# A change to a kernel

A Trainium2 kernel in raw Bass. Each change is traced through the code before it is run; then its result is given, and at the end why.

## The inputs

From the reference program:

~~~python
D_MODEL = 1024
BATCH = 1
SEQ = 512
DEPTH = 1
N_META = 16
CONV_DIM = 512
CONV_WIDTH = 31
RET_HEADS = 4
RET_DK = 128
RET_DV = 256
RET_CHUNK = 128
ROPE_BASE = 10000.0
PEER_HEADS = 8
PEER_NKEYS = 128
PEER_NEXPERTS = PEER_NKEYS * PEER_NKEYS
PEER_DKEY = 256
PEER_TOPK = 16
PEER_BLOCK = 256
EPS = 1e-6
QK_W = RET_HEADS * RET_DK
V_W = RET_HEADS * RET_DV
IN_COLS = 2 * CONV_DIM + 2 * QK_W + 2 * V_W + 2 * D_MODEL
SPLIT_POINTS = (
    CONV_DIM,
    2 * CONV_DIM,
    2 * CONV_DIM + QK_W,
    2 * CONV_DIM + 2 * QK_W,
    2 * CONV_DIM + 2 * QK_W + V_W,
    2 * CONV_DIM + 2 * QK_W + 2 * V_W,
    2 * CONV_DIM + 2 * QK_W + 2 * V_W + D_MODEL,
)
kernel_name = "hybrid_conv_retention_peer_block"
_drawn_inputs = setup_inputs
def setup_inputs(seed: int = 0) -> dict:
    key = jax.random.key(seed)
    ks = jax.random.split(key, 20)
    f32 = jnp.float32
    nrm = lambda k, shape, s: jax.random.normal(k, shape, f32) * s
    return {
        "x": nrm(ks[0], (BATCH, SEQ, D_MODEL), 1.0),
        "meta_tokens": nrm(ks[1], (N_META, D_MODEL), 1.0),
        "norm_mix_g": 1.0 + nrm(ks[2], (DEPTH, D_MODEL), 0.01),
        "w_in": nrm(ks[3], (DEPTH, D_MODEL, IN_COLS), D_MODEL ** -0.5),
        "conv_dw_w": nrm(ks[4], (DEPTH, CONV_WIDTH, CONV_DIM), CONV_WIDTH ** -0.5),
        "conv_dw_b": nrm(ks[5], (DEPTH, CONV_DIM), 0.01),
        "conv_ln_g": 1.0 + nrm(ks[6], (DEPTH, CONV_DIM), 0.01),
        "conv_ln_b": nrm(ks[7], (DEPTH, CONV_DIM), 0.01),
        "conv_proj_w": nrm(ks[8], (DEPTH, CONV_DIM, D_MODEL), CONV_DIM ** -0.5),
        "ret_proj_w": nrm(ks[9], (DEPTH, V_W, D_MODEL), V_W ** -0.5),
        "w_out": nrm(ks[10], (DEPTH, D_MODEL, D_MODEL), D_MODEL ** -0.5),
        "norm_ffn_g": 1.0 + nrm(ks[11], (DEPTH, D_MODEL), 0.01),
        "peer_w_q": nrm(ks[12], (DEPTH, D_MODEL, PEER_HEADS * PEER_DKEY), D_MODEL ** -0.5),
        "peer_sub_keys": nrm(ks[13], (DEPTH, PEER_HEADS, 2, PEER_NKEYS, PEER_DKEY // 2), (PEER_DKEY // 2) ** -0.5),
        "peer_u": nrm(ks[14], (DEPTH, PEER_NEXPERTS, D_MODEL), D_MODEL ** -0.5),
        "peer_v": nrm(ks[15], (DEPTH, PEER_NEXPERTS, D_MODEL), 0.5),
        "norm_final_g": 1.0 + nrm(ks[16], (D_MODEL,), 0.01),
    }
def setup_inputs(seed=0):
    import zlib
    import numpy as np
    out = dict(_drawn_inputs(seed))
    spreads = {}
    factors = {'conv_dw_b': 7.789,
     'conv_ln_g': 53.616,
     'conv_ln_b': 56.031,
     'norm_final_g': 187.903,
     'norm_mix_g': 8.53,
     'norm_ffn_g': 21.161}
    for name, (base, spread) in spreads.items():
        noise = np.random.default_rng([zlib.crc32(name.encode()), seed]).standard_normal(out[name].shape)
        drawn = base * np.exp(spread * noise) if base else spread * noise
        out[name] = __import__('jax').numpy.asarray(drawn.astype(out[name].dtype))
    for name, factor in factors.items():
        out[name] = (out[name] * factor).astype(out[name].dtype)
    return out
~~~

## The kernel

This version passes the check below. Parts that the changes do not touch are left out, as marked.

~~~python
from contextlib import ExitStack
import numpy as np
import concourse.bass as bass
from concourse import mybir
P = 128
D = 1024
T = 512
META = 16
L = META + T
NT = T // P
KD = D // P
CONV = 512
TAPS = 31
CT = CONV // P
HEADS = 4
DV = 256
PAD = TAPS - 1 - META
N = 512
HALF = L // 2
PH = 8
NK = 128
TOP = 16
GROUPS = NT * PH
SLOTS = 8
BANKS = 8
EPS = 1e-6
LOWEST = -3.4e38
f32 = mybir.dt.float32
bf16 = mybir.dt.bfloat16
u32 = mybir.dt.uint32
# ... lines 31 to 37 stand in the diff
    units += [("q", h, 0, "dve") for h in range(HEADS)]
    units += [("k", h, i, "dve") for h in range(HEADS) for i in range(2)]
    units += [("v", n, t, "act") for n in range(2) for t in range(NT + 1)]
    units += [("g", n, t, "dve") for n in range(2) for t in range(NT)]
    for h in range(HEADS + 1):
        if h < HEADS:
            units += [("sc", h, j, "dve") for j in range(NT + 1)]
        if h > 0:
            units += [("pv", h - 1, i, "dve") for i in range(NT)]
    units += [("gc", 0, t, "act") for t in range(NT)]
    units += [("mean", 0, 0, "dve")]
    units += [("gc", 1, t, "act") for t in range(NT)]
    units += [("gr", 0, t, "act") for t in range(NT)]
# ... lines 51 to 78 stand in the diff
    ctx = ExitStack()
    with ctx:
        def sem(name):
            return ctx.enter_context(nc.semaphore(name))
        words = {}
        total = 0
        def region(name, size):
            nonlocal total
            words[name] = (total, size)
            total += size
# ... lines 89 to 97 left out
        region("W", WSLOTS * KD * N)
        region("XN2", NT * D)
        region("MT", D)
# ... lines 101 to 107 stand in the diff
        assert total * 4 <= 212800, total * 4
        arena = ctx.enter_context(nc.sbuf_tensor("arena", [P, total], f32))
        def view(name, offset=0, size=None):
# ... lines 111 to 122 stand in the diff
        v_meta = view("V", NT * D, D)
        q_t = view("R1", 0, HEADS * T).rearrange("p (h t) -> p h t", h=HEADS)
        k_t = view("R1", HEADS * T, HEADS * L).rearrange("p (h t) -> p h t", h=HEADS)
# ... lines 126 to 129 left out
        big_b = view("R1", 0, NT * D).rearrange("p (t d) -> p t d", t=NT)
        big_c = view("R1", NT * D, NT * D).rearrange("p (t d) -> p t d", t=NT)
        hb = view("LTB", 0, CT * (PAD + L)).rearrange("p (c t) -> p c t", c=CT)
        oT = view("LTB").rearrange("p (k t) -> p k t", k=KD)
# ... lines 134 to 144 stand in the diff
        stat, eps = view("SMALL", 4 * 34, 60), view("SMALL", 4 * 34 + 60, 1)
        q_top = view("TMP", 0, 2 * N).rearrange("p (b n) -> p b n", b=2)
        ring0 = words["BIGA"][0]
        u_ring = arena[:, ring0:ring0 + SLOTS * D].rearrange("p (s d) -> p s d", s=SLOTS)
        v_ring = arena[:, ring0 + SLOTS * D:ring0 + 2 * SLOTS * D].rearrange("p (s d) -> p s d", s=SLOTS)
        diag = arena[:, ring0 + 2 * SLOTS * D:ring0 + 2 * SLOTS * D + SLOTS * P].rearrange("p (s n) -> p s n", s=SLOTS)
        x_cur = view("G1")
        junk = view("MT", 0, N).bitcast(bf16)
        small, used = {}, 0
# ... lines 154 to 157 left out
        for name, size in (("pair", 2 * NK), ("rest", NK), ("vals", 2 * TOP), ("keyf", 2 * TOP), ("top", TOP),
                           ("posf", 2 * TOP), ("chosen", 2 * TOP), ("act", TOP), ("arg", TOP), ("th", TOP),
                           ("gate", TOP), ("w", 2 * TOP), ("soft", 8), ("iota", TOP)):
# ... lines 161 to 167 stand in the diff
        tmp_wide = view("TMP", 0, 2 * N)
        final_sq = junk
        little("expd", TOP)
        gate_exp = small["expd"]
# ... lines 172 to 178 left out
        banks = [ctx.enter_context(nc.psum_tensor(f"bank{i}", [P, N], f32))[:, :] for i in range(BANKS)]
# ... lines 180 to 183 left out
        key_in = [sem(f"key_in{i}") for i in range(2)]
        unit_done = sem("unit_done")
        emptied = {"act": sem("act_emptied"), "dve": sem("dve_emptied")}
# ... lines 187 to 193 left out
        conv_done, centered, squared, scaled, conv_sig, conv_act = (
            sem(n) for n in ("conv_done", "centered", "squared", "scaled", "conv_sig", "conv_act"))
        merged, h_ready, h_ssq, xn2_ready = (sem(n) for n in ("merged", "h_ready", "h_ssq", "xn2_ready"))
        x_again = sem("x_again")
        scores_ready = sem("scores_ready")
        top_ready, soft_ready = sem("top_ready"), sem("soft_ready")
        idx_ready, arg_ready, tanh_ready, w_ready = (sem(n) for n in ("idx_ready", "arg_ready", "tanh_ready", "w_ready"))
        u_in = [sem(f"u_in{i}") for i in range(SLOTS)]
        v_in = [sem(f"v_in{i}") for i in range(SLOTS)]
# ... lines 203 to 227 stand in the diff
        def _(sp):
            sp.dma_start(meta_t[0:META, :], meta).then_inc(x_in, 16)
            sp.dma_start(X, x.rearrange("(t p) d -> p t d", p=P)).then_inc(x_in, 16)
# ... lines 231 to 237 stand in the diff
                dst = W[:, c % WSLOTS, :]
                if name == "conv":
                    dst, src = dst.rearrange("p (k n) -> p k n", k=CT), src
                else:
                    dst, src = dst.rearrange("p (k n) -> p k n", k=KD), src[:, n * N:(n + 1) * N]
                sp.dma_start(dst, src.rearrange("(k p) n -> p k n", p=P)).then_inc(w_in_slot[c % WSLOTS], 16)
            load_chunk(0)
            for dst, src in ((cosv, cosine), (sinv, sine), (dk, decay), (cw, conv_w), (cb, conv_b), (lg, ln_g), (lb, ln_b)):
# ... lines 246 to 263 stand in the diff
                sp.wait_ge(y_out, t + 1)
                sp.dma_start(out[t * P:(t + 1) * P, :], xn2[:, t, :]).then_inc(stored, 16)
            sp.wait_ge(stored, 16 * NT)
# ... lines 267 to 277 stand in the diff
                return last
            def transpose_tile(stage, t, src):
                for half in range(2):
                    bank = open_bank(stage, t, half)
                    for i in range(4):
                        k = 4 * half + i
                        last = nc.tensor.transpose(bank[:, i * P:(i + 1) * P], src[:, k * P:(k + 1) * P], ident)
                    last.then_inc(unit_done, 1)
            def channels_first(stage, n, cuts):
                w = wait_chunk(pe, "in", n)
                for m in range(4):
# ... lines 289 to 296 stand in the diff
                    kd = len(lhs)
                    cols = slice(0, N) if cut is None else cut
                    product(bank[0:lhs[0].shape[1], :], [(lhs[k], w[:, k, cols]) for k in range(kd)]).then_inc(unit_done, 1)
# ... lines 300 to 305 left out
            for k in range(KD):
                last = nc.tensor.transpose(bank[:, k * META:(k + 1) * META], meta_t[0:META, k * P:(k + 1) * P], ident[0:META, 0:META])
# ... lines 308 to 339 left out
            tokens_first("gc", 0, "in", 8, x_tile, range(NT))
            pe.wait_ge(conv_done, CT)
            bank = open_bank("mean", 0)
            product(bank, [(ones, cv[:, c, :]) for c in range(CT)]).then_inc(unit_done, 1)
            tokens_first("gc", 1, "in", 9, x_tile, range(NT))
            tokens_first("gr", 0, "in", 10, x_tile, range(NT))
            pe.wait_ge(squared, CT)
            bank = open_bank("var", 0)
            product(bank, [(ones, squares[:, c, :]) for c in range(CT)]).then_inc(unit_done, 1)
            tokens_first("gr", 1, "in", 11, x_tile, range(NT))
            pe.wait_ge(og_done, HEADS * NT)
# ... lines 351 to 402 stand in the diff
            act.wait_ge(x_in, 32)
            roots = [0]
            def rms(src, junk, at, count, ready, rows=P):
                roots[0] += 1
                column = stat[0:rows, at:at + 1]
                A(junk, src, ACT.Square, accum_out=column).then_inc(act_step, 1)
                act.wait_ge(act_step, roots[0])
                A(column, column, ACT.Sqrt, scale=1.0 / count, bias=eps[0:rows, :]).then_inc(ready, 1)
# ... lines 411 to 414 left out
            def empty(stage, i, j, dst, shape=None, func=ACT.Copy):
                bank = wait_unit(act, stage, i, j)
                src = bank[0:dst.shape[0], :] if shape is None else shape(bank)
                A(dst, src, func).then_inc(emptied["act"], 1)
# ... lines 419 to 459 left out
            A(tmp[:, 0, :], tmp[:, 0, :], ACT.Sqrt).then_inc(root_ready, 1)
            for c in range(CT):
                act.wait_ge(scaled, c + 1)
                A(squares[:, c, :], cv[:, c, :], ACT.Sigmoid, scale=lg[:, c:c + 1], bias=lb[:, c:c + 1]).then_inc(conv_sig, 1)
            for t in range(NT):
                empty("gr", 1, t, big_c[:, t, N:D], None, ACT.Sigmoid)
# ... lines 466 to 507 stand in the diff
        @block.vector
        def _(dve):
            TT, TS, STT = nc.vector.tensor_tensor, nc.vector.tensor_scalar, nc.vector.scalar_tensor_tensor
            steps = [0]
            def link(ins):
                steps[0] += 1
                ins.then_inc(dve_step, 1)
                dve.wait_ge(dve_step, steps[0])
# ... lines 516 to 598 left out
            TS(tmp[:, 0, :], bank, EPS, None, ALU.add).then_inc(emptied["dve"], 1)
            dve.wait_ge(root_ready, 1)
            link(nc.vector.reciprocal(tmp[:, 1, :], tmp[:, 0, :]))
            for c in range(CT):
                dve.wait_ge(squared, c + 1)
                TT(cv[:, c, :], cv[:, c, :], tmp[:, 1, :], ALU.mult).then_inc(scaled, 1)
            for c in range(CT):
# ... lines 606 to 638 stand in the diff
                    src = pair[:, side * NK:(side + 1) * NK]
                    v8 = [vals[:, side * TOP + 8 * i:side * TOP + 8 * i + 8] for i in range(2)]
                    i8 = [ids[:, side * TOP + 8 * i:side * TOP + 8 * i + 8] for i in range(2)]
# ... lines 642 to 670 left out
            chained = [0]
            def chain(ins):
                chained[0] += 1
                ins.then_inc(group_step, 1)
                dve.wait_ge(group_step, chained[0])
            link(nc.vector.memset(scores[:, GROUPS * 2 * NK:(GROUPS + 1) * 2 * NK], 0.0))
            nc.vector.memset(small["gate"], 0.0).then_inc(u_used, SLOTS)
            dve.sem_inc(v_used, SLOTS)
# ... lines 679 to 715 stand in the diff
                link(nc.vector.reciprocal(stat[:, 40 + t:41 + t], stat[:, 40 + t:41 + t]))
                STT(xn2[:, t, :], X[:, t, :], stat[:, 40 + t:41 + t], x_cur, ALU.mult, ALU.mult).then_inc(y_out, 1)
        @block.gpsimd
# ... lines 719 to 725 stand in the diff
                    for table, ring, arrived, used in ((peer_u, u_ring, u_in, u_used), (peer_v, v_ring, v_in, v_used)):
                        for k in range(TOP):
                            pool.wait_ge(used, group * TOP + (i * TOP + k + 1))
                            pool.sem_inc(slots_found, 1)
                            pool.indirect_dma_start(ring[:, k % SLOTS, :], None, table,
                                                    bass.IndirectOffsetOnAxis(experts[:, i * TOP + k:i * TOP + k + 1], 0)).then_inc(arrived[k % SLOTS], 16)
_NAMES = ["x", "meta", "w_in", "conv_w", "conv_b", "ln_g", "ln_b", "conv_proj", "ret_proj", "w_out", "mix_g", "ffn_g",
          "final_g", "peer_wq", "keys", "peer_u", "peer_v", "cosine", "sine", "decay", "identity"]
def _tables():
    half = P // 2
# ... lines 736 to 743 left out
def kernel(x, meta_tokens, norm_mix_g, w_in, conv_dw_w, conv_dw_b, conv_ln_g, conv_ln_b, conv_proj_w, ret_proj_w,
# ... lines 745 to 761 left out
    for name in _NAMES:
        arrays[f"in_{name}"] = np.ascontiguousarray(given[name])
        args.append(nc.dram_tensor(f"in_{name}", arrays[f"in_{name}"].shape, f32, kind="ExternalInput").ap())
# ... lines 765 to 768 left out
~~~

## The check

Each version is built for the chip and then run in the instruction-level simulator with its race detector on. The run must end, and the outputs must be finite and agree with the reference within bounds. A version can fail by a data race, a semaphore race, a deadlock, NaN or inf, wrong values, a read of memory that it has not written, or a refusal by the build. The simulator fills memory that was never written with NaN and refuses most reads of bytes that still belong to an earlier tile.

## Change 1, to the kernel above

~~~diff
--- before.py
+++ after.py
@@ -31,7 +31,8 @@
 ALU = mybir.AluOpType
 ACT = mybir.ActivationFunctionType
 AX = mybir.AxisListType
-def plan_banks():
+REST = range(1, NT)
+def first_units():
     units = [("xT", 0, 0, "act")] + [("xT", t, i, "act") for t in range(1, NT + 1) for i in range(2)]
     units += [("b", c, i, "act") for c in range(CT) for i in range(2)]
     units += [("a", c, i, "dve") for c in range(CT) for i in range(2)]
@@ -51,28 +52,64 @@
     units += [("var", 0, 0, "dve")]
     units += [("gr", 1, t, "act") for t in range(NT)]
     units += [("oT", t, i, "act") for t in range(NT) for i in range(2)]
-    units += [("cp", n, t, "dve") for n in range(2) for t in range(NT)]
-    units += [("rp", n, t, "dve") for n in range(2) for t in range(NT)]
-    units += [("mT", t, i, "act") for t in range(NT) for i in range(2)]
-    units += [("wo", n, t, "dve") for n in range(2) for t in range(NT)]
-    units += [("zT", t, i, "act") for t in range(NT) for i in range(2)]
+    units += [(stage, n, 0, "dve") for stage in ("cp", "rp") for n in range(2)]
+    units += [("mT", 0, i, "act") for i in range(2)]
+    units += [("wo", n, 0, "dve") for n in range(2)]
+    units += [("zT", 0, i, "act") for i in range(2)]
+    for c in range(5):
+        if c < 4:
+            units += [("wq0", c, 0, "act")]
+        if c > 0:
+            units += [("s0", c - 1, 0, "act")]
+    return units
+def background():
+    units = [("cp", n, t, "dve", 3.4) for t in REST for n in range(2)]
+    units += [("rp", n, t, "dve", 6.8) for t in REST for n in range(2)]
+    units += [("mT", t, i, "act", 0.3) for t in REST for i in range(2)]
+    units += [("wo", n, t, "dve", 6.8) for t in REST for n in range(2)]
+    units += [("zT", t, i, "act", 0.3) for t in REST for i in range(2)]
     for hp in range(2 * PH + 1):
         if hp < 2 * PH:
-            units += [("wq", hp, 0, "act")]
+            units += [("wq", hp, 0, "act", 5.1)]
         if hp > 0:
-            units += [("s", hp - 1, 0, "act")]
-    at, nth, count = {}, [], {"act": 0, "dve": 0}
-    for u, (stage, i, j, owner) in enumerate(units):
+            units += [("s", hp - 1, 0, "act", 0.7)]
+    whole = sum(u[4] for u in units)
+    ahead = 20.4
+    at, steps = 0.0, []
+    for stage, i, j, owner, cost in units:
+        at += cost
+        place = int(max(0.0, at - ahead) / (whole - ahead) * 108)
+        if at <= ahead:
+            place = -1
+        steps.append((place, "unit", stage, i, j, owner))
+        if stage == "wo" and i == 1:
+            steps += [(place + 1, "act", "rms", j, 0, None), (place + 2, "dve", "norm", j, 0, None)]
+    return sorted(steps, key=lambda step: step[0])
+def plan_banks():
+    plan, holder, count, turn = {}, {}, {"act": 0, "dve": 0}, 0
+    rest = [step[2:6] for step in background() if step[1] == "unit"]
+    for n, (stage, i, j, owner) in enumerate(first_units() + rest):
+        beside = n >= len(first_units())
+        if beside and n == len(first_units()):
+            turn = 0
+        bank = 2 + turn % (BANKS - 2) if beside else turn % BANKS
+        turn += 1
         count[owner] += 1
-        at[stage, i, j] = u
-        nth.append((owner, count[owner]))
-    return at, nth
+        plan[stage, i, j] = (n, bank, holder.get(bank), (owner, count[owner]))
+        holder[bank] = (stage, i, j)
+        if n == len(first_units()) - 1:
+            plan["before the sum"] = [holder[0], holder[1]]
+    return plan
 def weight_chunks():
-    order = [("in", n) for n in (1, 0, 2, 3, 4, 5, 6, 7, 8, 9, 10, 11)]
-    return order + [("conv", 0), ("ret", 0), ("ret", 1), ("out", 0), ("out", 1)] + [("q", n) for n in range(4)]
+    order = [("in", n, 0) for n in (1, 0, 2, 3, 4, 5, 6, 7, 8, 9, 10, 11)]
+    for turn in range(2):
+        order += [("conv", 0, turn), ("ret", 0, turn), ("ret", 1, turn), ("out", 0, turn), ("out", 1, turn)]
+        order += [("q", n, turn) for n in range(4)]
+    return order
 def block_kernel(nc, x, meta, w_in, conv_w, conv_b, ln_g, ln_b, conv_proj, ret_proj, w_out, mix_g,
                  ffn_g, final_g, peer_wq, keys, peer_u, peer_v, cosine, sine, decay, identity, out):
-    at, nth = plan_banks()
+    plan = plan_banks()
+    steps_beside = background()
     chunks = weight_chunks()
     chunk_at = {c: n for n, c in enumerate(chunks)}
     WSLOTS = 2
@@ -101,7 +138,7 @@
         region("G1", D)
         region("G2", D)
         region("TMP", 4 * N)
-        region("KEY", 2 * NK)
+        region("KEY", 2 * 4 * NK)
         region("IDENT", P)
         region("ONES", 2 * P)
         region("SMALL", 4 * 34 + 64)
@@ -111,12 +148,16 @@
             start, full = words[name]
             return arena[:, start + offset:start + offset + (full - offset if size is None else size)]
         xT = view("LTA").rearrange("p (k t) -> p k t", k=KD)
-        mT = view("LTA", 0, KD * T).rearrange("p (k t) -> p k t", k=KD)
-        cv = view("CV").rearrange("p (c t) -> p c t", c=CT)
+        squares = view("CV").rearrange("p (c t) -> p c t", c=CT)
         dk = view("DK").rearrange("p (h t) -> p h t", h=HEADS)
         start_s = words["LTA"][0]
         scores = arena[:, start_s:start_s + (GROUPS + 1) * 2 * NK]
         scores_t = scores[:, 0:GROUPS * 2 * NK].rearrange("p (t s k) -> p t s k", t=NT, s=2 * PH)
+        rest_at = start_s + PH * 2 * NK
+        rest_b = arena[:, rest_at:rest_at + 3 * D].rearrange("p (t d) -> p t d", t=3)
+        rest_c = arena[:, rest_at + 3 * D:rest_at + 6 * D].rearrange("p (t d) -> p t d", t=3)
+        m_rest = arena[:, rest_at + 3 * D:rest_at + 6 * D].rearrange("p (k t) -> p k t", k=KD)
+        m_first = view("V", 0, D).rearrange("p (k t) -> p k t", k=KD)
         X = view("X").rearrange("p (t d) -> p t d", t=NT)
         big_a = view("BIGA").rearrange("p (t d) -> p t d", t=NT)
         v_x = view("V", 0, NT * D).rearrange("p (t d) -> p t d", t=NT)
@@ -134,11 +175,11 @@
         W = view("W").rearrange("p (w n) -> p w n", w=WSLOTS)
         xn2 = view("XN2").rearrange("p (t d) -> p t d", t=NT)
         cosv, sinv = view("XN2", 0, L), view("XN2", L, L)
-        squares = view("XN2", 2 * L, CT * T).rearrange("p (c t) -> p c t", c=CT)
+        cv = view("XN2", 2 * L, CT * T).rearrange("p (c t) -> p c t", c=CT)
         meta_t = view("MT")
         g1, g2 = view("G1"), view("G2")
         tmp = view("TMP").rearrange("p (b n) -> p b n", b=4)
-        key_t = view("KEY").rearrange("p (b n) -> p b n", b=2)
+        key_t = view("KEY").rearrange("p (b s n) -> p b s n", b=2, s=4)
         ident, ones = view("IDENT"), view("ONES", 0, P)
         cw = view("SMALL", 0, CT * TAPS).rearrange("p (c w) -> p c w", c=CT)
         cb, lg, lb = (view("SMALL", CT * TAPS + i * CT, CT) for i in range(3))
@@ -161,7 +202,8 @@
             little(name, size)
         pair_scores = view("MT", N, TOP * TOP)
         hot = view("MT", N + TOP * TOP, TOP * TOP)
-        rest2 = view("G2", 0, TOP * TOP)
+        rest2 = hot
+        junk_beside = arena[:, words["R1"][0] + 7 * D:words["R1"][0] + 7 * D + N].bitcast(bf16)
         zeros = view("ONES", P, P)
         soft, weights = small["soft"], small["w"]
         X_flat, xn2_flat = view("X"), view("XN2")
@@ -203,25 +245,27 @@
         u_used, v_used = sem("u_used"), sem("v_used")
         diag_ready = sem("diag_ready")
         y_done, y_copied = sem("y_done"), sem("y_copied")
-        slots_found = sem("slots_found")
+        slots_found, gates_moved = sem("slots_found"), sem("gates_moved")
         act_step, root_ready = sem("act_step"), sem("root_ready")
         group_step, tile_set, iota_set = sem("group_step"), sem("tile_set"), sem("iota_set")
         fin_ssq, y_out, g_final_in, stored = (sem(n) for n in ("fin_ssq", "y_out", "g_final_in", "stored"))
         block = ctx.enter_context(nc.Block())
         def wait_unit(eng, stage, i, j=0):
-            u = at[stage, i, j]
-            eng.wait_ge(unit_done, u + 1)
-            return banks[u % BANKS]
+            n, bank, _, _ = plan[stage, i, j]
+            eng.wait_ge(unit_done, n + 1)
+            return banks[bank]
         def wait_emptied(eng, stage, i, j=0):
-            owner, n = nth[at[stage, i, j]]
+            owner, n = plan[stage, i, j][3]
             eng.wait_ge(emptied[owner], n)
-        def wait_chunk(eng, name, n):
-            c = chunk_at[name, n]
+        def wait_chunk(eng, name, n, turn=0):
+            c = chunk_at[name, n, turn]
             eng.wait_ge(w_in_slot[c % WSLOTS], 16 * (c // WSLOTS + 1))
             return W[:, c % WSLOTS, :].rearrange("p (k n) -> p k n", k=CT if name == "conv" else KD)
         last_of = dict(zip(chunks, [("b", 3, 1), ("a", 3, 1), ("q", 3, 0), ("k", 3, 1), ("v", 0, NT), ("v", 1, NT),
                                     ("g", 0, 3), ("g", 1, 3), ("gc", 0, 3), ("gc", 1, 3), ("gr", 0, 3), ("gr", 1, 3),
-                                    ("cp", 1, 3), ("rp", 0, 3), ("rp", 1, 3), ("wo", 0, 3), ("wo", 1, 3)]
+                                    ("cp", 1, 0), ("rp", 0, 0), ("rp", 1, 0), ("wo", 0, 0), ("wo", 1, 0)]
+                            + [("wq0", n, 0) for n in range(4)]
+                            + [("cp", 1, 3), ("rp", 0, 3), ("rp", 1, 3), ("wo", 0, 3), ("wo", 1, 3)]
                             + [("wq", 4 * n + 3, 0) for n in range(4)]))
         spans = [(0, HALF), (HALF, L)]
         @block.sync
@@ -231,7 +275,7 @@
             sp.dma_start(g1, mix_g.partition_broadcast(P)).then_inc(gains_in, 16)
             sp.dma_start(ident, identity).then_inc(ident_in, 16)
             def load_chunk(c):
-                name, n = chunks[c]
+                name, n, _ = chunks[c]
                 src = {"in": w_in, "conv": conv_proj, "ret": ret_proj, "out": w_out, "q": peer_wq}[name]
                 if c >= WSLOTS:
                     wait_unit(sp, *last_of[chunks[c - WSLOTS]])
@@ -246,18 +290,16 @@
                 sp.dma_start(dst, src).then_inc(tables_in, 16)
             sp.dma_start(g2, ffn_g.partition_broadcast(P)).then_inc(gains_in, 16)
             for c in range(1, len(chunks)):
-                if chunks[c] == ("out", 0):
+                if chunks[c] == ("out", 0, 0):
                     wait_unit(sp, "xT", NT, 1)
                     sp.dma_start(X, x.rearrange("(t p) d -> p t d", p=P)).then_inc(x_again, 16)
-                if chunks[c][0] == "q":
-                    for hp in range(4 * chunks[c][1], 4 * chunks[c][1] + 4):
-                        if hp >= 2:
-                            wait_unit(sp, "s", hp - 2)
-                        if hp == 4 * chunks[c][1] + 0:
-                            load_chunk(c)
-                        sp.dma_start(key_t[:, hp % 2, :], keys[:, hp, :]).then_inc(key_in[hp % 2], 16)
-                else:
-                    load_chunk(c)
+                load_chunk(c)
+                name, n, turn = chunks[c]
+                if name == "q":
+                    load = 4 * turn + n
+                    if load >= 2:
+                        wait_unit(sp, *[("s0", load - 2), ("s", 4 * (load - 6) + 3)][load >= 6])
+                    sp.dma_start(key_t[:, load % 2, :, :], keys[:, 4 * n:4 * n + 4, :]).then_inc(key_in[load % 2], 16)
             sp.wait_ge(w_ready, GROUPS)
             sp.dma_start(x_cur, final_g.partition_broadcast(P)).then_inc(g_final_in, 16)
             for t in range(NT):
@@ -267,11 +309,10 @@
         @block.tensor
         def _(pe):
             def open_bank(stage, i, j=0):
-                u = at[stage, i, j]
-                if u >= BANKS:
-                    owner, n = nth[u - BANKS]
-                    pe.wait_ge(emptied[owner], n)
-                return banks[u % BANKS]
+                _, bank, before, _ = plan[stage, i, j]
+                if before:
+                    wait_emptied(pe, *before)
+                return banks[bank]
             def product(out_ap, pairs):
                 for n, (lhs, rhs) in enumerate(pairs):
                     last = nc.tensor.matmul(out_ap, lhs, rhs, start=n == 0, stop=n == len(pairs) - 1)
@@ -289,8 +330,8 @@
                     for j, (a, b) in enumerate(cuts):
                         bank = open_bank(stage, m, j)
                         product(bank[:, 0:b - a], [(w[:, k, m * P:(m + 1) * P], xT[:, k, a:b]) for k in range(KD)]).then_inc(unit_done, 1)
-            def tokens_first(stage, i, name, n, lhs_of, tiles, cut=None):
-                w = wait_chunk(pe, name, n)
+            def tokens_first(stage, i, name, n, lhs_of, tiles, cut=None, turn=0):
+                w = wait_chunk(pe, name, n, turn)
                 for t in tiles:
                     bank = open_bank(stage, i, t)
                     lhs = lhs_of(t)
@@ -351,52 +392,96 @@
             for t in range(NT):
                 transpose_tile("oT", t, big_a[:, t, :])
             pe.wait_ge(conv_act, CT)
+            wait_emptied(pe, "oT", NT - 1, 1)
+            def conv_cols(t):
+                return [cv[:, c, t * P:(t + 1) * P] for c in range(CT)]
+            def o_cols(t):
+                return [oT[:, k, t * P:(t + 1) * P] for k in range(KD)]
+            def m_cols(t):
+                return [m_rest[:, k, (t - 1) * P:t * P] if t else m_first[:, k, :] for k in range(KD)]
+            def pe_unit(stage, i, j, turn):
+                if stage == "cp":
+                    tokens_first("cp", i, "conv", 0, conv_cols, [j], slice(i * N, (i + 1) * N), turn)
+                elif stage == "rp":
+                    tokens_first("rp", i, "ret", i, o_cols, [j], None, turn)
+                elif stage == "mT":
+                    if j == 0:
+                        pe.wait_ge(merged, 2 * i + 2)
+                        transpose_tile("mT", i, rest_b[:, i - 1, :] if i else big_b[:, 0, :])
+                elif stage == "wo":
+                    wait_emptied(pe, "mT", j, 1)
+                    tokens_first("wo", i, "out", i, m_cols, [j], None, turn)
+                elif stage == "zT":
+                    if j == 0:
+                        pe.wait_ge(xn2_ready, i + 1)
+                        transpose_tile("zT", i, xn2[:, i, :])
+                elif stage == "wq":
+                    wait_emptied(pe, "zT", NT - 1, 1)
+                    w, m = wait_chunk(pe, "q", i // 4, 1), i % 4
+                    bank = open_bank("wq", i)
+                    product(bank[:, 0:3 * P], [(w[:, k, m * P:(m + 1) * P], oT[:, k, P:T]) for k in range(KD)]).then_inc(unit_done, 1)
+                elif stage == "s":
+                    wait_emptied(pe, "wq", i)
+                    load = 4 + i // 4
+                    pe.wait_ge(key_in[load % 2], 16 * (load // 2 + 1))
+                    bank = open_bank("s", i)
+                    for t in range(3):
+                        last = nc.tensor.matmul(bank[:, t * NK:(t + 1) * NK], q_top[:, i % 2, t * P:(t + 1) * P], key_t[:, load % 2, i % 4, :], start=True, stop=True)
+                    last.then_inc(unit_done, 1)
+            for stage, j in (("cp", 0), ("rp", 0)):
+                for n in range(2):
+                    pe_unit(stage, n, j, 0)
+            pe_unit("mT", 0, 0, 0)
             for n in range(2):
-                tokens_first("cp", n, "conv", 0, lambda t: [cv[:, c, t * P:(t + 1) * P] for c in range(CT)], range(NT), slice(n * N, (n + 1) * N))
-            wait_emptied(pe, "oT", NT - 1, 1)
-            for n in range(2):
-                tokens_first("rp", n, "ret", n, lambda t: [oT[:, k, t * P:(t + 1) * P] for k in range(KD)], range(NT))
-            for t in range(NT):
-                pe.wait_ge(merged, NT + t + 1)
-                transpose_tile("mT", t, big_b[:, t, :])
-            wait_emptied(pe, "mT", NT - 1, 1)
-            for n in range(2):
-                tokens_first("wo", n, "out", n, lambda t: [mT[:, k, t * P:(t + 1) * P] for k in range(KD)], range(NT))
-            for t in range(NT):
-                pe.wait_ge(xn2_ready, t + 1)
-                transpose_tile("zT", t, xn2[:, t, :])
-            wait_emptied(pe, "zT", NT - 1, 1)
-            for hp in range(2 * PH + 1):
-                if hp < 2 * PH:
-                    w = wait_chunk(pe, "q", hp // 4)
-                    m = hp % 4
-                    bank = open_bank("wq", hp)
-                    product(bank, [(w[:, k, m * P:(m + 1) * P], oT[:, k, :]) for k in range(KD)]).then_inc(unit_done, 1)
-                if hp > 0:
-                    g = hp - 1
-                    wait_emptied(pe, "wq", g)
+                pe_unit("wo", n, 0, 0)
+            pe_unit("zT", 0, 0, 0)
+            wait_emptied(pe, "zT", 0, 1)
+            for c in range(5):
+                if c < 4:
+                    w = wait_chunk(pe, "q", c)
+                    bank = open_bank("wq0", c)
+                    for m in range(4):
+                        last = product(bank[:, m * P:(m + 1) * P], [(w[:, k, m * P:(m + 1) * P], oT[:, k, 0:P]) for k in range(KD)])
+                    last.then_inc(unit_done, 1)
+                if c > 0:
+                    g = c - 1
+                    wait_emptied(pe, "wq0", g)
                     pe.wait_ge(key_in[g % 2], 16 * (g // 2 + 1))
-                    bank = open_bank("s", g)
-                    for t in range(NT):
-                        last = nc.tensor.matmul(bank[:, t * NK:(t + 1) * NK], q_top[:, g % 2, t * P:(t + 1) * P], key_t[:, g % 2, :], start=True, stop=True)
+                    bank = open_bank("s0", g)
+                    for m in range(4):
+                        last = nc.tensor.matmul(bank[:, m * NK:(m + 1) * NK], q_top[:, g % 2, m * P:(m + 1) * P], key_t[:, g % 2, m, :], start=True, stop=True)
                     last.then_inc(unit_done, 1)
             y = [banks[0], banks[1]]
-            wait_emptied(pe, "s", 2 * PH - 1)
-            with pe.Fori(0, NT) as t:
+            for before in plan["before the sum"]:
+                wait_emptied(pe, *before)
+            def open_sum(t):
                 pe.wait_ge(y_copied, t * 2 + 1)
                 for n in range(2):
                     nc.tensor.matmul(y[n], ident, X_flat[:, bass.ds(t * D + n * N, N)], start=True, stop=False)
-                with pe.Fori(0, PH // 2) as half:
-                    group = t * PH + half * 2
-                    for k in range(2 * TOP):
-                        pe.wait_ge(diag_ready, group * TOP + (k + 1))
-                        pe.wait_ge(v_in[k % SLOTS], group * (16 * TOP // SLOTS) + 16 * (k // SLOTS + 1))
-                        for n in range(2):
-                            last = nc.tensor.matmul(y[n], diag[:, k % SLOTS, :], v_ring[:, k % SLOTS, n * N:(n + 1) * N], start=False, stop=False)
-                        last.then_inc(v_used, 1)
+            def add_row(group, k):
+                pe.wait_ge(diag_ready, group * TOP + (k + 1))
+                pe.wait_ge(v_in[k % SLOTS], group * (16 * TOP // SLOTS) + 16 * (k // SLOTS + 1))
+                for n in range(2):
+                    last = nc.tensor.matmul(y[n], diag[:, k % SLOTS, :], v_ring[:, k % SLOTS, n * N:(n + 1) * N], start=False, stop=False)
+                last.then_inc(v_used, 1)
+            def close_sum():
                 for n in range(2):
                     last = nc.tensor.matmul(y[n][:, 0:2], zeros, zeros[:, 0:2], start=False, stop=True)
                 last.then_inc(y_done, 1)
+            open_sum(0)
+            for place in range(-1, PH * TOP):
+                if place >= 0:
+                    add_row(place // TOP, place % TOP)
+                for at, kind, stage, i, j, _ in steps_beside:
+                    if at == place and kind == "unit":
+                        pe_unit(stage, i, j, 1)
+            close_sum()
+            with pe.Fori(1, NT) as t:
+                open_sum(t)
+                with pe.Fori(0, PH // 2) as half:
+                    for k in range(2 * TOP):
+                        add_row(t * PH + half * 2, k)
+                close_sum()
         @block.scalar
         def _(act):
             A = nc.scalar.activation
@@ -466,42 +551,73 @@
             for t in range(NT):
                 for i in range(2):
                     empty("oT", t, i, oT[:, 4 * i:4 * i + 4, t * P:(t + 1) * P], four)
-            for t in range(NT):
-                for i in range(2):
-                    empty("mT", t, i, mT[:, 4 * i:4 * i + 4, t * P:(t + 1) * P], four)
-            for t in range(NT):
-                act.wait_ge(h_ready, NT + t + 1)
-                rms(X[:, t, :], tmp_wide, 24 + t, D, h_ssq)
-            for t in range(NT):
-                for i in range(2):
-                    empty("zT", t, i, oT[:, 4 * i:4 * i + 4, t * P:(t + 1) * P], four)
-            for hp in range(2 * PH + 1):
-                if hp < 2 * PH:
-                    if hp >= 2:
-                        wait_unit(act, "s", hp - 2)
-                    empty("wq", hp, 0, q_top[:, hp % 2, :])
-                if hp > 0:
-                    empty("s", hp - 1, 0, scores_t[:, :, hp - 1, :], four)
-                    wait_emptied(act, "s", hp - 1)
-                    act.sem_inc(scores_ready, 3 if hp == 2 * PH else 1)
+            def act_step_beside(kind, stage, i, j):
+                if kind == "act":
+                    act.wait_ge(h_ready, 2 * i + 2)
+                    rms(X[:, i, :], tmp_wide if i == 0 else junk_beside, 24 + i, D, h_ssq)
+                elif stage == "mT":
+                    if i:
+                        empty("mT", i, j, m_rest[:, 4 * j:4 * j + 4, (i - 1) * P:i * P], four)
+                    else:
+                        empty("mT", 0, j, m_first[:, 4 * j:4 * j + 4, :], four)
+                elif stage == "zT":
+                    empty("zT", i, j, oT[:, 4 * j:4 * j + 4, i * P:(i + 1) * P], four)
+                elif stage == "wq":
+                    if i >= 2:
+                        wait_unit(act, "s", i - 2)
+                    empty("wq", i, 0, q_top[:, i % 2, 0:3 * P], lambda b: b[:, 0:3 * P])
+                elif stage == "s":
+                    empty("s", i, 0, scores_t[:, 1:NT, i, :], lambda b: b[:, 0:3 * NK].rearrange("p (t k) -> p t k", t=3))
+                    if i == 2 * PH - 1:
+                        wait_emptied(act, "s", i)
+                        act.sem_inc(scores_ready, 1)
+            for i in range(2):
+                act_step_beside("unit", "mT", 0, i)
+            act_step_beside("act", "rms", 0, 0)
+            for i in range(2):
+                act_step_beside("unit", "zT", 0, i)
+            for c in range(5):
+                if c < 4:
+                    if c >= 2:
+                        wait_unit(act, "s0", c - 2)
+                    empty("wq0", c, 0, q_top[:, c % 2, :])
+                if c > 0:
+                    empty("s0", c - 1, 0, scores_t[:, 0, 4 * (c - 1):4 * c, :], four)
+                    wait_emptied(act, "s0", c - 1)
+                    act.sem_inc(scores_ready, 1)
             def softmax(count):
                 act.wait_ge(top_ready, count)
                 A(gate_exp, small["top"], ACT.Exp, bias=soft[:, 0:1], accum_out=soft[:, 1:2]).then_inc(soft_ready, 1)
+            def tanh(group):
+                act.wait_ge(arg_ready, group + 1)
+                A(small["th"], small["arg"], ACT.Tanh, scale=float(np.sqrt(2 / np.pi))).then_inc(tanh_ready, 1)
+                act.wait_ge(w_ready, group + 1)
+            def diagonal(group, i, k):
+                act.wait_ge(v_used, group * TOP + (k + 1))
+                A(diag[:, k % SLOTS, :], ident, ACT.Copy, scale=weights[:, i * TOP + k:i * TOP + k + 1]).then_inc(diag_ready, 1)
+            def copy_sum(t):
+                act.wait_ge(y_done, t + 1)
+                for n in range(2):
+                    A(X_flat[:, bass.ds(t * D + n * N, N)], banks[n], ACT.Copy).then_inc(y_copied, 1)
             softmax(1)
-            with act.Fori(0, NT) as t:
+            for h in range(PH):
+                tanh(h)
+                for k in range(TOP):
+                    diagonal(h, h % 2, k)
+                    for at, kind, stage, i, j, owner in steps_beside:
+                        if at // TOP == h and min(at % TOP + 8, TOP - 1) == k and (kind == "act" or owner == "act"):
+                            act_step_beside(kind, stage, i, j)
+                softmax(h + 2)
+            copy_sum(0)
+            with act.Fori(1, NT) as t:
                 with act.Fori(0, PH // 2) as half:
                     for i in range(2):
                         group = t * PH + half * 2 + i
-                        act.wait_ge(arg_ready, group + 1)
-                        A(small["th"], small["arg"], ACT.Tanh, scale=float(np.sqrt(2 / np.pi))).then_inc(tanh_ready, 1)
-                        act.wait_ge(w_ready, group + 1)
+                        tanh(group)
                         for k in range(TOP):
-                            act.wait_ge(v_used, group * TOP + (k + 1))
-                            A(diag[:, k % SLOTS, :], ident, ACT.Copy, scale=weights[:, i * TOP + k:i * TOP + k + 1]).then_inc(diag_ready, 1)
+                            diagonal(group, i, k)
                         softmax(group + 2)
-                act.wait_ge(y_done, t + 1)
-                for n in range(2):
-                    A(X_flat[:, bass.ds(t * D + n * N, N)], banks[n], ACT.Copy).then_inc(y_copied, 1)
+                copy_sum(t)
             act.wait_ge(y_copied, 2 * NT + 1)
             for t in range(NT):
                 rms(X[:, t, :], final_sq, 40 + t, D, fin_ssq)
@@ -606,33 +722,44 @@
                 dve.wait_ge(conv_sig, c + 1)
                 link(TS(cv[:, c, :], cv[:, c, :], lg[:, c:c + 1], lb[:, c:c + 1], ALU.mult, ALU.add))
                 TT(cv[:, c, :], cv[:, c, :], squares[:, c, :], ALU.mult).then_inc(conv_act, 1)
-            for n in range(2):
-                for t in range(NT):
-                    wait_emptied(dve, "gc", n, t)
-                    bank = wait_unit(dve, "cp", n, t)
-                    cols = big_b[:, t, n * N:(n + 1) * N]
-                    TT(cols, bank, cols, ALU.mult).then_inc(emptied["dve"], 1)
-            for n in range(2):
-                for t in range(NT):
-                    wait_emptied(dve, "gr", n, t)
-                    wait_emptied(dve, "cp", n, t)
-                    bank = wait_unit(dve, "rp", n, t)
-                    cols, gated = big_b[:, t, n * N:(n + 1) * N], big_c[:, t, n * N:(n + 1) * N]
-                    TT(gated, bank, gated, ALU.mult).then_inc(emptied["dve"], 1)
-                    wait_emptied(dve, "rp", n, t)
-                    TT(cols, cols, gated, ALU.add).then_inc(merged, 1)
+            def dve_step_beside(kind, stage, i, j):
+                cols = slice(i * N, (i + 1) * N)
+                if stage in ("cp", "rp"):
+                    gate_b, gate_c = (rest_b[:, j - 1, cols], rest_c[:, j - 1, cols]) if j else (big_b[:, 0, cols], big_c[:, 0, cols])
+                if stage == "cp":
+                    bank = wait_unit(dve, "cp", i, j)
+                    TT(gate_b, bank, gate_b, ALU.mult).then_inc(emptied["dve"], 1)
+                elif stage == "rp":
+                    wait_emptied(dve, "cp", i, j)
+                    bank = wait_unit(dve, "rp", i, j)
+                    TT(gate_c, bank, gate_c, ALU.mult).then_inc(emptied["dve"], 1)
+                    wait_emptied(dve, "rp", i, j)
+                    TT(gate_b, gate_b, gate_c, ALU.add).then_inc(merged, 1)
+                elif stage == "wo":
+                    bank = wait_unit(dve, "wo", i, j)
+                    TT(X[:, j, cols], bank, X[:, j, cols], ALU.add).then_inc(emptied["dve"], 1)
+                    wait_emptied(dve, "wo", i, j)
+                    dve.sem_inc(h_ready, 1)
+                elif kind == "dve":
+                    dve.wait_ge(h_ssq, i + 1)
+                    link(nc.vector.reciprocal(stat[:, 24 + i:25 + i], stat[:, 24 + i:25 + i]))
+                    STT(xn2[:, i, :], X[:, i, :], stat[:, 24 + i:25 + i], g2, ALU.mult, ALU.mult).then_inc(xn2_ready, 1)
+            def dve_beside(places):
+                for at, kind, stage, i, j, owner in steps_beside:
+                    if at in places and (kind == "dve" or owner == "dve"):
+                        dve_step_beside(kind, stage, i, j)
+            def dve_beside_ahead(n):
+                ahead = [step for step in steps_beside if step[0] == -1]
+                for at, kind, stage, i, j, owner in ahead[n:n + 1]:
+                    dve_step_beside(kind, stage, i, j)
+            wait_emptied(dve, "gr", 1, 0)
+            for stage in ("cp", "rp"):
+                for n in range(2):
+                    dve_step_beside("unit", stage, n, 0)
             dve.wait_ge(x_again, 16)
             for n in range(2):
-                for t in range(NT):
-                    bank = wait_unit(dve, "wo", n, t)
-                    cols = X[:, t, n * N:(n + 1) * N]
-                    TT(cols, bank, cols, ALU.add).then_inc(emptied["dve"], 1)
-                    wait_emptied(dve, "wo", n, t)
-                    dve.sem_inc(h_ready, 1)
-            for t in range(NT):
-                dve.wait_ge(h_ssq, t + 1)
-                link(nc.vector.reciprocal(stat[:, 24 + t:25 + t], stat[:, 24 + t:25 + t]))
-                STT(xn2[:, t, :], X[:, t, :], stat[:, 24 + t:25 + t], g2, ALU.mult, ALU.mult).then_inc(xn2_ready, 1)
+                dve_step_beside("unit", "wo", n, 0)
+            dve_step_beside("dve", "norm", 0, 0)
             def route(parity, before_idx):
                 pair, rest, vals, keyf = small["pair"], small["rest"], small["vals"], small["keyf"]
                 for side in range(2):
@@ -679,37 +806,61 @@
             dve.sem_inc(y_copied, 1)
             dve.wait_ge(u_used, SLOTS)
             dve.wait_ge(iota_set, 1)
-            dve.wait_ge(scores_ready, 2)
+            dve.wait_ge(scores_ready, 1)
             chain(nc.vector.tensor_copy(small["pair"], scores[:, 0:2 * NK]))
             route(0, lambda: None)
-            with dve.Fori(0, NT) as t:
+            def load_tile(t):
                 nc.vector.tensor_copy(x_cur, xn2_flat[:, bass.ds(t * D, D)]).then_inc(tile_set, 1)
+            def dot(group, k):
+                dve.wait_ge(u_in[k % SLOTS], group * (16 * TOP // SLOTS) + 16 * (k // SLOTS + 1))
+                nc.vector.tensor_tensor_reduce(out=junk, in0=u_ring[:, k % SLOTS, :], in1=x_cur, scale=1.0, scalar=0.0,
+                                               op0=ALU.mult, op1=ALU.add, accum_out=small["act"][:, k:k + 1]).then_inc(u_used, 1)
+                dve.wait_ge(u_used, group * TOP + (SLOTS + k + 1))
+            def weigh(group, i):
+                dots, arg = small["act"], small["arg"]
+                chain(TT(arg, dots, dots, ALU.mult))
+                chain(TS(arg, arg, 0.044715, 1.0, ALU.mult, ALU.add))
+                chain(TT(arg, arg, dots, ALU.mult))
+                dve.sem_inc(arg_ready, 1)
+                dve.wait_ge(soft_ready, group + 1)
+                chain(nc.vector.reciprocal(soft[:, 2:3], soft[:, 1:2]))
+                chain(TS(small["gate"], gate_exp, soft[:, 2:3], 0.5, ALU.mult, ALU.mult))
+                dve.wait_ge(tanh_ready, group + 1)
+                chain(STT(arg, small["th"], 1.0, dots, ALU.add, ALU.mult))
+                chain(TT(weights[:, i * TOP:(i + 1) * TOP], arg, small["gate"], ALU.mult))
+                dve.sem_inc(w_ready, 1)
+            def route_next(group, i):
+                chain(nc.vector.tensor_copy(small["pair"], scores[:, bass.ds(group * 2 * NK + 2 * NK, 2 * NK)]))
+                route(1 - i, lambda: dve.wait_ge(v_used, group * TOP + SLOTS))
+            def restart_chain():
+                dve.sem_clear(group_step)
+                chained[0] = 0
+            load_tile(0)
+            dve.wait_ge(tile_set, 1)
+            dve.wait_ge(gates_moved, 2)
+            for h in range(PH):
+                restart_chain()
+                for k in range(TOP):
+                    dot(h, k)
+                    if h == 0 and k % 2:
+                        dve_beside_ahead(k // 2)
+                    elif h > 0 and k % 2:
+                        dve_beside([(h - 1) * TOP + 8 + k // 2])
+                weigh(h, h % 2)
+                dve.wait_ge(scores_ready, 5 if h == PH - 1 else (h + 1) // 2 + 1)
+                route_next(h, h % 2)
+                dve_beside(range(h * TOP, h * TOP + 8))
+            with dve.Fori(1, NT) as t:
+                load_tile(t)
                 with dve.Fori(0, PH // 2) as half:
                     for i in range(2):
                         group = t * PH + half * 2 + i
-                        dve.sem_clear(group_step)
-                        chained[0] = 0
+                        restart_chain()
                         dve.wait_ge(tile_set, t + 1)
                         for k in range(TOP):
-                            dve.wait_ge(u_in[k % SLOTS], group * (16 * TOP // SLOTS) + 16 * (k // SLOTS + 1))
-                            nc.vector.tensor_tensor_reduce(out=junk, in0=u_ring[:, k % SLOTS, :], in1=x_cur, scale=1.0, scalar=0.0,
-                                                           op0=ALU.mult, op1=ALU.add, accum_out=small["act"][:, k:k + 1]).then_inc(u_used, 1)
-                            dve.wait_ge(u_used, group * TOP + (SLOTS + k + 1))
-                        dots, arg = small["act"], small["arg"]
-                        chain(TT(arg, dots, dots, ALU.mult))
-                        chain(TS(arg, arg, 0.044715, 1.0, ALU.mult, ALU.add))
-                        chain(TT(arg, arg, dots, ALU.mult))
-                        dve.sem_inc(arg_ready, 1)
-                        dve.wait_ge(tanh_ready, group + 1)
-                        chain(STT(arg, small["th"], 1.0, dots, ALU.add, ALU.mult))
-                        dve.wait_ge(soft_ready, group + 1)
-                        chain(nc.vector.reciprocal(soft[:, 2:3], soft[:, 1:2]))
-                        chain(TS(small["gate"], gate_exp, soft[:, 2:3], 0.5, ALU.mult, ALU.mult))
-                        chain(TT(weights[:, i * TOP:(i + 1) * TOP], arg, small["gate"], ALU.mult))
-                        dve.sem_inc(w_ready, 1)
-                        dve.wait_ge(scores_ready, half * 4 + (2 * i + 4))
-                        chain(nc.vector.tensor_copy(small["pair"], scores[:, bass.ds(group * 2 * NK + 2 * NK, 2 * NK)]))
-                        route(1 - i, lambda: dve.wait_ge(v_used, group * TOP + SLOTS))
+                            dot(group, k)
+                        weigh(group, i)
+                        route_next(group, i)
             dve.wait_ge(g_final_in, 16)
             for t in range(NT):
                 dve.wait_ge(fin_ssq, t + 1)
@@ -719,7 +870,14 @@
         def _(pool):
             wait_emptied(pool, "g", 1, NT - 1)
             nc.gpsimd.iota(small["iota"], pattern=[[1, TOP]], base=0, channel_multiplier=0, allow_small_or_imprecise_dtypes=True).then_inc(iota_set, 1)
-            wait_unit(pool, "mT", NT - 1, 1)
+            for stage in ("gc", "gr"):
+                wait_emptied(pool, stage, 1, NT - 1)
+            wait_unit(pool, "gr", 1, NT - 1)
+            pool.wait_ge(conv_act, CT)
+            nc.gpsimd.tensor_copy(rest_b, big_b[:, 1:NT, :]).then_inc(gates_moved, 1)
+            nc.gpsimd.tensor_copy(rest_c, big_c[:, 1:NT, :]).then_inc(gates_moved, 1)
+            pool.wait_ge(gates_moved, 2)
+            wait_unit(pool, "wo", 1, 0)
             with pool.Fori(0, GROUPS, 2) as group:
                 for i in range(2):
                     pool.wait_ge(idx_ready, group + (i + 1))
~~~

### Trace

1. Hunks in order.
   - `background()` and `plan_banks()`: tiles 1–3 of cp/rp/mT/wo/zT, and wq/s, become steps placed among the 128 rows of tile 0. First units use banks 0–7, background units 2–7.
   - `weight_chunks`: the five projection chunks and four q chunks load twice.
   - KEY grows from 256 to 1024 words.
   - Views: `cv` and `squares` swap homes. `rest_b`, `rest_c`, `m_rest` lie inside the scores range, `m_first` in V; `rest2` becomes `hot`; `junk_beside` in R1.
   - `gates_moved` is new; the wait helpers use `plan`.
   - SP: key loads of two heads.
   - PE: tile 0 first, then rows with `pe_unit` between them.
   - ACT: `act_step_beside` between diagonals.
   - DVE: `dve_step_beside` between dots and after routes.
   - Pool: two copies of gates, and a later start.

2. Places. The six cp units cost 20.4 in all, which equals `ahead`, so they get place -1 (rounding could make the last one 0). `whole` = 20.4+40.8+1.8+40.8+1.8+81.6+11.2 = 198.4, and the scale is 108/178.
   - rp(0,1) 4, rp(1,1) 8, rp(0,2) 12, rp(1,2) 16, rp(0,3) 20, rp(1,3) 24 (40.8 → 24.75).
   - mT(1,0) 41.1 → 24.94 → 24; mT(1,1) and mT(2..3) 25.
   - wo: 29, 34, 38, 42, 46, 50. rms 35, 43, 51; norm 36, 44, 52.
   - zT: 50, 50, then four at 51.

3. Does `dve_beside_ahead` consume every place -1 step? At h=0, odd k gives n = 0..7 and there are at most six steps. A sixth step rounded to place 0 would be met by `range(0, 8)` after the route. This closes.

4. Key and weight reload. Turn-1 conv is chunk 21 and waits `last_of[chunks[19]]` = wq0,2, which comes before the background. Loads 4 and 5 wait s0,2 and s0,3; load 6 waits s,3 and load 7 waits s,7. PE waits `16 * (load // 2 + 1)`: load 4 → 48 on `key_in[0]`, its third load. This agrees.

5. Is there a cycle at the tightest place, 51? PE does row 51, then zT(3,0) waits `xn2_ready` 4. DVE runs norm 3 after `route_next(3)`, which needs `v_used` 56, that is 48 rows, already done. Norm 3 needs `h_ssq` 4 from rms 3. ACT runs rms 3 after `diagonal(3, 1, 11)`, which waits `v_used` 60, that is 52 rows: rows 0–51 are done. rms 3 sorts before the place-51 zT steps, since it was appended first. There is no cycle.

6. Place 25: PE waits `merged` 8 for mT(3,0). The last merge, rp(1,3) at place 24, runs in DVE at h=2, k=1, since (2-1)*16+8+0 = 24. That dot needs the gather of group 2, behind Pool's last v gather of group 1, which waits `v_used` 32: 24 rows, all done. ACT sits at h=1, k=15, whose diagonal is issued. No cycle here either.

7. The cv swap. `cv` now starts at XN2 word 1056 (2L). xn2 tile 0 is words 0–1023, clear of it. Tile 1 overlaps it, written by norm 1 at place 36; all cp matmuls come earlier, and norm 1 follows wo, which follows rp, which follows cp. This closes.

8. The gate copies. Pool waits gc and gr emptied, the gr(1,3) unit and `conv_act`, so xT and `squares` are done with before LTA and what follows are overwritten. DVE waits `gates_moved` 2 before its first background step. Pool starts gathering only after that copy and the wo(1,0) unit. Pool touches SBUF only, which is legal. Closed.

9. `m_rest` against `rest_c`. Both are `arena[:, rest_at + 3 * D:rest_at + 6 * D]`. `rest_c` is tile-major: tiles 1, 2, 3 at words 0–1023, 1024–2047, 2048–3071. `m_rest` is k-major with 384 words per k. The emptying of mT(1,·) writes `m_rest[:, k, 0:128]`:
   - k=3: words 1152–1279, in tile 2's gate, columns 128–255.
   - k=6: words 2304–2431, tile 3, columns 256–383.
   - k=7: words 2688–2815, tile 3, columns 640–767, the half that rp(1,3) multiplies.

   So tile 1's transposed result lands over gates of tiles 2 and 3. Does anything hold ACT until DVE has used them?

10. ACT's guard is `wait_unit(act, "mT", 1, j)`. PE produces mT(1,0) and mT(1,1) at place 24 after `pe.wait_ge(merged, 2 * i + 2)` = 4: two merges of tile 0, then rp(0,1) and rp(1,1). `open_bank` adds a holder. Background turn 12 is bank 2, last held by turn 6 = rp(0,1); turn 13 is bank 3, held by rp(1,1). Thus PE needs only tile 1's rp to be emptied. rp(1,3) was issued by PE just before, at place 24, in another bank; its matmul's completion says nothing of DVE's read of the gate.

11. Can another chain order it? ACT reaches place 24 at h=1: min(24%16+8, 15) = 15, after `diagonal(1, 1, 15)`, which waits `v_used` 32, 24 rows. Those waits reach PE rows and `w_ready` 2 from `weigh(1)`. DVE handles rp(1,2) and rp(0,3), places 16 and 20, only after `route_next(1)`, and rp(1,3) only in h=2 at k=1. All three follow `weigh(1)` in DVE's program. rp(0,3) at place 20 has its matmul done, but PE does not wait for its emptying until the bank is reused by mT(3,0), turn 16. `softmax(3)` waits `top_ready` 3 but stands after these ACT steps. Nothing joins DVE's later read to ACT's write.

12. The conflict in words: ACT writes 2688–2815 (mT(1,1), k=7). DVE executes `TT(gate_c, bank, gate_c, ALU.mult)` for rp(1,3), reading and writing words 2560–3071. The overview in the Trainium skill says engines run in parallel and synchronize only through semaphores, so these are unordered. If ACT goes first, tile 3's gate is replaced by transposed values, and DVE's write then destroys part of `m_rest` for tile 1. The result would also be wrong, but the unordered pair itself is what a race detector reports.

13. Remaining places. `m_first` in V is read by wo tile 0 before Pool gathers, by `wait_unit(pool, "wo", 1, 0)`. `junk_beside` is R1 words 7168–7679; whether `diag` covers these depends on the region lines left out. The same holds for the space total after KEY's extra 3072 bytes. `rest2 = hot` depends on the route lines left out. None of these carries the verdict.

14. Weighing. The schedule itself appears free of cycles, and the values up to place 23 look sound. The certain fault is the overlay of `m_rest` on `rest_c`: mT of tile 1 is released by `merged` 4 while six merges are still missing their guarantee. The forecast is a data race between ACT's mT emptying and DVE's rp multiply, with wrong values as its consequence.

Verdict before the run: it fails with a data race (chance of passing: 5 in 100).

### Result

The version failed with a data race.

~~~text
RaceCondition: Single-core race (core 0)
WRITE(arena) without proper synchronization with prior op READ(arena) which is DVE instruction #452, but this WRITE is only synchronized with DVE instructions through #421.
Prior Instruction I-4443 : DVE TensorTensor wait:S[dve_emptied]>=82 out=[dt.float32@arena_set+3584:[[53064, 128], [1, 512]]] in=[dt.float32@arena_set+3584:[[53064, 128], [1, 512]], dt.float32@arena_set+6656:[[53064, 128], [1, 512]]] op=AluOpType.add  update:S[merged]++1
Current Instruction I-2838 : ACT Activation wait:S[unit_done]>=149 out=[dt.float32@arena_set+6656:[[53064, 128], [384, 4], [1, 128]]] in=[dt.float32@bank3_set:[[512, 128], [1, 512]], 0, 1, 0] func=ActivationFunctionType.Copy  update:S[act_emptied]++1
~~~

## Trying a fix

Steps 9 to 11 found it: WRITE +6656, bank3, is ACT emptying mT(1,1); READ #452 is DVE's rp(1,2) add into +3584. PE must wait for all eight merges. Likewise `junk_beside` likely lies under the live ring or `diag`; `tmp_wide` is idle until background wq.

~~~diff
--- before.py
+++ after.py
@@ -204,5 +204,4 @@
         hot = view("MT", N + TOP * TOP, TOP * TOP)
         rest2 = hot
-        junk_beside = arena[:, words["R1"][0] + 7 * D:words["R1"][0] + 7 * D + N].bitcast(bf16)
         zeros = view("ONES", P, P)
         soft, weights = small["soft"], small["w"]
@@ -407,5 +406,5 @@
                 elif stage == "mT":
                     if j == 0:
-                        pe.wait_ge(merged, 2 * i + 2)
+                        pe.wait_ge(merged, 2 * NT if i else 2)
                         transpose_tile("mT", i, rest_b[:, i - 1, :] if i else big_b[:, 0, :])
                 elif stage == "wo":
@@ -555,5 +554,5 @@
                 if kind == "act":
                     act.wait_ge(h_ready, 2 * i + 2)
-                    rms(X[:, i, :], tmp_wide if i == 0 else junk_beside, 24 + i, D, h_ssq)
+                    rms(X[:, i, :], tmp_wide, 24 + i, D, h_ssq)
                 elif stage == "mT":
                     if i:
~~~

`merged` 8 follows every gate read, and `unit_done` carries it to ACT. Pool needs 24 rows for group 2, already done at place 24, so DVE reaches rp(1,3) without a cycle. The squares end before wq refills `q_top`, and s0 has finished reading it. No space is added. The left-out route with `rest2 = hot`, and region order, remain the risks; a second hidden fault is possible. Chance of passing: 72 in 100.

The patched version passed the check.

The run confirms that waiting for all eight merges removes the reported race; the patched version was not run on a chip. "PE must wait" is too strong: an ACT wait on `merged` before emptying mT(1,0) would do. The cure holds PE at place 24. The `junk_beside` hunk rests on left-out region lines and was not run alone. "`tmp_wide` is idle until background wq" is false: its words hold `q_top` for wq0 and s0 first.

## Why change 1 failed

The deciding rule comes from the code and the message: a write over reused memory must be ordered after every old read of those words. Before the change `mT` lay in LTA and the gates in R1, so emptying a transpose could not touch a gate, and a wait for one tile's own merges was enough. A chip would be exposed too: the Trainium skill's overview says the engines run in parallel and unsynchronized concurrent access is a real hazard.

The trace in hindsight. Steps 9 to 11 decided it: the overlay, the release at `merged` 4, and no chain from ACT to DVE's later merges. Step 14 is false in "six merges are still missing": eight less four leaves four outside `merged` 4, and of these only step 11's three lack a guarantee. Step 1's "a later start" for Pool does not hold in unit order: wo(1,0) is now the eighth unit after the oT units, where mT(3,1) was the twenty-fourth. Step 12's pair, rp(1,3)'s multiply, is equally unordered in the code but is not the reported one; the patch's wait covers both. Step 13 rested on left-out region lines. The patched version drops `junk_beside`, so whether it met `diag` stays open; its pass settles the space total and `rest2 = hot` for the checker.

To carry over. When a transposed buffer is laid over a tile-major one and the work is split tile by tile, compute which old tiles each new tile's columns cover, and check that the write is ordered after every read of those tiles, by the writer's own wait or through another engine's.
